# A change to a kernel

A Trainium2 kernel in raw Bass for eight cores. Each change is traced through the code before it is run; then its result is given, and at the end why.

## The inputs

From the reference program:

~~~python
D_MODEL = 1024
BATCH = 32
SEQ = 2048
DEPTH = 1
MIX_WIDTH = D_MODEL
POOL_WIDTH = MIX_WIDTH // 2
POOL_WINDOWS = (2, 4, 8, 16)
POOL_GROUPS = len(POOL_WINDOWS)
POOL_CH = POOL_WIDTH // POOL_GROUPS
SGU_WIDTH = MIX_WIDTH - POOL_WIDTH
SGU_HEADS = 4
SGU_HD = SGU_WIDTH // SGU_HEADS
CHUNK = 128
IN_COLS = POOL_WIDTH + 2 * SGU_WIDTH
D_FF = int(math.ceil((8 * D_MODEL / 3) / 256) * 256)
LN_EPS = 1e-5
DEEPNORM_ALPHA = float((2.0 * DEPTH) ** 0.25)
DEEPNORM_BETA = float((8.0 * DEPTH) ** -0.25)
kernel_name = "hybrid_pool_sgu_deepnorm_layer"
def setup_inputs(seed: int = 0) -> dict:
    key = jax.random.key(seed)
    ks = jax.random.split(key, 16)
    f32 = jnp.float32
    def nrm(k, shape, scale):
        return jax.random.normal(k, shape, f32) * scale
    return {
        "x": jax.random.normal(ks[0], (BATCH, SEQ, D_MODEL), f32),
        "w_in": nrm(ks[1], (DEPTH, D_MODEL, IN_COLS), D_MODEL ** -0.5),
        "pool_w": nrm(ks[2], (DEPTH, POOL_GROUPS, POOL_CH, POOL_CH), POOL_CH ** -0.5),
        "pool_scale": 1.0 + nrm(ks[3], (DEPTH, POOL_WIDTH), 0.1),
        "sgu_ln_g": 1.0 + nrm(ks[4], (DEPTH, SGU_WIDTH), 0.01),
        "sgu_ln_b": nrm(ks[5], (DEPTH, SGU_WIDTH), 0.01),
        "sgu_w": nrm(ks[6], (DEPTH, SGU_HEADS, CHUNK, CHUNK), CHUNK ** -0.5),
        "sgu_b": 1.0 + nrm(ks[7], (DEPTH, SGU_HEADS, CHUNK), 0.01),
        "w_out": nrm(ks[8], (DEPTH, MIX_WIDTH, D_MODEL), MIX_WIDTH ** -0.5 * DEEPNORM_BETA),
        "ln1_g": 1.0 + nrm(ks[9], (DEPTH, D_MODEL), 0.01),
        "ln1_b": nrm(ks[10], (DEPTH, D_MODEL), 0.01),
        "w_gate_up": nrm(ks[11], (DEPTH, D_MODEL, 2 * D_FF), D_MODEL ** -0.5),
        "w_down": nrm(ks[12], (DEPTH, D_FF, D_MODEL), D_FF ** -0.5 * DEEPNORM_BETA),
        "ln2_g": 1.0 + nrm(ks[13], (DEPTH, D_MODEL), 0.01),
        "ln2_b": nrm(ks[14], (DEPTH, D_MODEL), 0.01),
    }
~~~

## The kernel

This version passes the check below. Parts that the changes do not touch are left out, as marked.

~~~python
import numpy as np
from contextlib import ExitStack
import concourse.bass as bass
import concourse.mybir as mybir
from concourse.bass_utils import run_bass_kernel_spmd
F32 = mybir.dt.float32
F16 = mybir.dt.float16
AF = mybir.ActivationFunctionType
ALU = mybir.AluOpType
N_CORES = 8
D = 1024
SEQ = 2048
TOK = 4 * SEQ
T = 1024
NT = TOK // T
DFF = 2816
NJ = DFF // 128
NH = NJ // 2
ALPHA = float(2.0 ** 0.25)
EPS = 1e-5
WINDOWS = (2, 4, 8, 16)
class Once:
    def __init__(self, engine):
        self.engine = engine
        self.seen = {}
    def wait_ge(self, sem, value):
        if self.seen.get(sem.name, 0) < value:
            self.seen[sem.name] = value
            self.engine.wait_ge(sem, value)
SEMAPHORES = (
    "pv pp pu pt pg pgu pdn po pset "
    "av ap au at as1 as2 as4 al1 al2 aq az afold "
    "dws dpw dBsg dbs dba dzv dsc dyl dcw dM dg1 dg2 ds1 da2 dm2 da1 dm1 dT dsum ddn das dnm1 dnm2 "
    "dx1 dy1 dx2 dy2 do dpr "
    "qset qhalo qpad qv1 qv2 qa1 qb1 qc1 qa2 qb2 "
    "tident tsmall tsb twoutp twouts tnorm "
    "tx00 tx01 tx1 tw0 tw1 tw2 tw3 tw4 tw5 tsin tsout"
).split()
GATE_HEAD = ((1, 0), (2, 0), (1, 1), (2, 1), (6, 0), (6, 1), (5, 0), (7, 0), (1, 2), (3, 0), (4, 0), (2, 2),
             (5, 1), (7, 1), (6, 2), (3, 1), (4, 1))
GATE_STEP = ((1, 0), (5, 1), (2, 0), (7, 1), (6, 0), (3, 1), (4, 1))
GATE_UP = GATE_HEAD + tuple((p, c - d) for c in range(3, NJ + 1) for p, d in GATE_STEP if c - d < NJ)
GATE_UP_AT = {x: i + 1 for i, x in enumerate(GATE_UP)}
N_GU = len(GATE_UP)
GU_BLOCK = {1: 0, 2: 1, 6: 2, 5: 3, 7: 4, 4: 5, 3: 6}
GU_SIDE = {1: "B11", 2: "B21", 6: "T2", 5: "T1", 7: "T3", 4: "T4", 3: "B22"}
GU_SUM = {5: 1, 7: 2, 6: 3, 3: 4}
HB = {"B11": 0, "B21": 1, "B22": 2, "T1": 3, "T2": 4, "T3": 5, "T4": 6}
XB = (5, 6, 7, 4)
TR_BANKS = (6, 7, 0, 4, 1, 3, 2, 5)
YB = (0, 1, 2, 3)
PLAIN_BANKS = (5, 6, 7, 4, 0, 1, 2, 3)
KPARTS = ((0, 4), (4, 8), (8, 11))
KSPLIT = ((0, 2), (2, 4), (4, 6), (6, 8), (8, 10), (10, 11))
COVER = {0: (0, 1), 1: (1, 2, 3), 2: (3, 4, 5), 3: (5, 6)}
ENDS_ON = {0: 20, 1: 21, 2: 21, 3: 21, 4: 18, 5: 19, 6: 19}
IN_ORDER = (0, 1, 4, 5, 2, 3)
PREP_BUF = (0, 1, 2, 0, 1, 2, 0, 1, 0, 1, 0)
PREP_STEP = (0, 0, 3, 4, 5, 6, 7, 7, 8, 8, 9, 10, 11, 12, 13, 14, 16, 17, 18, 19, 20, 21)
def n_prep(q, k):
    return PREP_BUF[:k].count(q)
def n_gu(t, name, j):
    return t * N_GU + GATE_UP_AT[(name, j)]
def n_dn(t, phase, i):
    return (phase * 8 + i + 1) if t == 0 else 96 + 28 * (t - 1) + phase * 4 + i + 1
def n_plain(chunk):
    return 16 * ((1 if chunk % 6 == 5 else 2) + (2 if chunk >= 7 else 0))
def n_dd(t, i):
    return i + 1 if t == 0 else 16 + 28 * (t - 1) + i + 1
def n_q2(t, i):
    return 2 * t + i // 4 + 1 if t + 1 < NT or i < 4 else 2 * t + i - 2
def row_slot(t, b):
    return b if b >= 4 or t % 2 == 0 else 8 + b
def chunk_table():
    at, had = {}, [0] * 7
    def put(key, slot):
        had[slot] += 1
        at[key] = (slot, had[slot])
# ... lines 79 to 90 left out
CHUNK = chunk_table()
def build_nc():
    nc = bass.Bass("TRN2", target_bir_lowering=False)
    def din(name, shape):
        return nc.dram_tensor(name, list(shape), F32, kind="ExternalInput").ap()
# ... lines 96 to 114 left out
    w_dn_d = din("w_down", [NH, 128, 4, 512])
    ident_d = din("c_ident", [128, 128])
    cw_d = din("c_cw", [128, 4, 16])
    out_d = nc.dram_tensor("out", [TOK, D], F32, kind="ExternalOutput").ap()
    scr_gu = nc.dram_tensor("scr_gu", [NJ, 128, 3584], F16, kind="Internal").ap()
    scr_dn = nc.dram_tensor("scr_dn", [7, 128, NH * 512], F16, kind="Internal").ap()
    scr_in = nc.dram_tensor("scr_in", [6, 128, 2048], F16, kind="Internal").ap()
    scr_out = nc.dram_tensor("scr_out", [4, 128, 2048], F16, kind="Internal").ap()
    with ExitStack() as es:
        def sb(name, shape, dt):
            return es.enter_context(nc.sbuf_tensor("sb_" + name, list(shape), dt))
        aR = sb("a", [128, 2 * NJ * 512], F16)
        hT = sb("hT", [128, 7 * 2048], F16)
        H = sb("h", [128, 12, D], F32)
        M = sb("mix", [128, 8, T], F16)
        XS = sb("xs", [128, 8192], F16)
# ... lines 131 to 149 left out
        ps = es.enter_context(nc.psum_tensor("ps", [128, 8, 512], F32))
        S = {n: es.enter_context(nc.semaphore("s_" + n)) for n in SEMAPHORES}
        def several(name, n):
            return [es.enter_context(nc.semaphore(f"s_{name}{i}")) for i in range(n)]
# ... lines 154 to 157 left out
        t_row, t_store = several("row", 12), several("store", 12)
        t_x = several("x", 2)
        t_prep, t_preps = several("prep", 3), several("preps", 3)
        def fv(region, byte_lo, n):
            return region[:, byte_lo // 2: byte_lo // 2 + 2 * n].bitcast(F32)
        def hv(region, byte_lo, n):
            return region[:, byte_lo // 2: byte_lo // 2 + n]
        def rw(s, lo=0, hi=2048):
            return ring[:, s * 2048 + lo: s * 2048 + hi]
        def rk4(s):
            return rw(s).rearrange("p (k c) -> p k c", k=4)
        def rk8(s):
            return rw(s).rearrange("p (k c) -> p k c", k=8)
        def gblk(j, i, n=1):
            o = (j % 4) * 3584 + i * 512
            return ring[:, o: o + n * 512]
        Xh = [XS[:, half * 4096:(half + 1) * 4096].rearrange("p (k t) -> p k t", k=8) for half in range(2)]
        A_HALF = NJ * 1024
        A11, A12, A21, A22 = 0, NH * 1024, A_HALF, A_HALF + NH * 1024
        E1 = 12288
        XP_O, XP_W, Y_O = 12288, 1280, 8192
        U_O, Z_O = A_HALF + 14336, A_HALF + 6144
# ... lines 180 to 186 left out
        def hTv(n, k0=0, k1=4):
            return hT[:, HB[n] * 2048 + k0 * 512: HB[n] * 2048 + k1 * 512]
        def h_side(n):
            return hTv(n).rearrange("p (k t) -> p k t", k=4)
# ... lines 191 to 195 left out
        def col(r, c):
            return st[:, r, c:c + 1]
        def cols(r0, n, c):
            return st[:, r0:r0 + n, c:c + 1]
        def row1(t, b):
            return (t % 2) * 8 + b
# ... lines 202 to 206 left out
        def a1v(j):
            return hv(aR, j * 1024, 512)
        def a2v(j):
            return hv(aR, A_HALF + j * 1024, 512)
        def prep_v(q, i, n=1):
            if q == 2:
                return hv(aR, 15360 + i * 1024, n * 512)
            v = H[:, 2 * q:2 * q + 2, :].rearrange("p a c -> p (a c)").bitcast(F16)
            return v[:, i * 512:(i + n) * 512]
        def mixh(h, half):
            return M[:, 4 + h, half * 512:half * 512 + 512]
        def pe_program(e):
            w = Once(e)
            def group(bank, pairs, start=True, stop=True):
                n = len(pairs)
                for i, (lhsT, rhs) in enumerate(pairs):
                    ins = e.matmul(ps[:, bank, :], lhsT=lhsT, rhs=rhs, start=start and i == 0,
                                   stop=stop and i == n - 1, skip_group_check=True)
                return ins
            def in_slot(t, i):
                return 1 + i if t < 2 else CHUNK[("in", t, i)][0]
            def in_weights(t, i):
                if t < 2:
                    w.wait_ge(S[f"tw{IN_ORDER[i]}"], 16)
                else:
                    s, n = CHUNK[("in", t, i)]
                    w.wait_ge(t_chunk[s], 16 * n)
            def x_half(t, half):
                if t:
                    w.wait_ge(t_x[half], 16 * t)
                elif half:
                    w.wait_ge(S["tx1"], 16)
                else:
                    w.wait_ge(S["tx00"], 16)
                    w.wait_ge(S["tx01"], 16)
            def v_stage(t):
                sl = [rk4(in_slot(t, i)) for i in range(2)]
                def pairs(b, k0, k1):
                    o = (b % 4) * 128
                    return [(Xh[b // 4][:, k, o:o + 128], sl[k // 4][:, k % 4, :]) for k in range(k0, k1)]
# ... lines 247 to 255 left out
                for b in range(4 if t == 0 else 0, 8):
# ... lines 257 to 259 left out
                    if t:
                        w.wait_ge(S["do"], 16 * (t - 1) + 9 + b)
                    group(b, pairs(b, 0, 8)).then_inc(S["pv"], 1)
            def channel_group(t, i, c, half, bank):
                x_half(t, half)
                wv = rk8(in_slot(t, i))
                return group(bank, [(wv[:, k, c * 128:c * 128 + 128], Xh[half][:, k, :]) for k in range(8)])
            def p_stage(t):
                for q in range(8):
                    in_weights(t, 2 + q // 4)
                    w.wait_ge(S["av"], 8 * t + q + 1)
                    channel_group(t, 2 + q // 4, (q // 2) % 2, q % 2, q).then_inc(S["pp"], 1)
            def u_stage(t, c, banks, free):
                for half in range(2):
                    q = 2 * c + half
                    in_weights(t, 4 + c // 2)
                    w.wait_ge(S[free[half][0]], free[half][1])
                    channel_group(t, 4 + c // 2, c % 2, half, banks[half]).then_inc(S["pu"], 1)
            def transposes(t, half, banks, free):
                w.wait_ge(S["tident"], 16)
                w.wait_ge(S["az"], 8 * t + 4 * half + 4)
                for i, k in enumerate((0, 4, 1, 5, 2, 6, 3, 7)):
                    w.wait_ge(S[free[i][0]], free[i][1])
                    pv = ps[:, banks[i], :].bitcast(F16)
                    for q in range(4):
                        ins = e.transpose(pv[:, q * 128:(q + 1) * 128], z16[half * 4 + q][:, k * 128:(k + 1) * 128],
                                          ident[:])
                    ins.then_inc(S["pt"], 1)
            def in_stage(t):
                v_stage(t)
                p_stage(t)
                if t == 0:
                    for c in range(2):
                        u_stage(0, c, (2 * c, 2 * c + 1), [("ap", 2 * c + 1 + h) for h in range(2)])
                    setup()
                    u_stage(0, 2, (4, 5), (("afold", 8), ("afold", 1)))
                    u_stage(0, 3, (6, 7), (("afold", 2), ("afold", 3)))
                    return
                p = t - 1
                transposes(p, 0, range(8), [("ap", 8 * t + i + 1) for i in range(8)])
                for c in range(3):
                    u_stage(t, c, (2 * c, 2 * c + 1), [("at", 16 * p + 2 * c + 1 + h) for h in range(2)])
                transposes(p, 1, TR_BANKS, [("at", 16 * p + 7), ("at", 16 * p + 8)]
                           + [("au", 8 * t + i + 1) for i in TR_BANKS[2:]])
                u_stage(t, 3, (6, 7), [("at", 16 * p + 9 + h) for h in range(2)])
# ... lines 305 to 325 left out
            def gate(t, k, bank):
                half, h = k // 4, k % 4
                w.wait_ge(S["dzv"], 8 * t + 4 * half + 4)
                for q in range(4):
                    ins = e.matmul(ps[:, bank, q * 128:(q + 1) * 128],
                                   lhsT=zv[:, half * 4 + q, h * 128:(h + 1) * 128], rhs=wsT[:, h, :],
                                   start=True, stop=True, skip_group_check=True)
                ins.then_inc(S["pg"], 1)
# ... lines 334 to 407 left out
            def gate_up(t):
                k = 0
                for n, (name, j) in enumerate(GATE_UP):
                    product(t, name, j)
                    c = j if name in (1, 2, 6) else j + 1
                    if n >= len(GATE_HEAD) and name in (2, 3) and t + 1 < NT and k < 8:
                        bank = 5 + (7 - k) % 3
                        if k >= 3:
                            w.wait_ge(S["dg1"], 8 * (t + 1) + k - 2)
                        elif bank == 5:
                            w.wait_ge(S["at"], 16 * t + 16)
                        else:
                            w.wait_ge(S["au"], 8 * (t + 2))
                        gate(t + 1, k, bank)
                        k += 1
                    if c == NJ and t:
                        down(t, n - (N_GU - 4))
                    elif c == NJ:
                        plain_down(n - (N_GU - 4))
# ... lines 427 to 514 left out
        def act_program(e):
            w = Once(e)
            def gelu_v(t, b):
                w.wait_ge(S["pv"], 8 * t + b + 1)
                if b >= 4 or t:
                    w.wait_ge(S["dzv"], 8 * t + b - 3)
                e.activation(out=gv[b % 4], in_=ps[:, b, :], func=AF.Gelu).then_inc(S["av"], 1)
            def copy_p(t, q):
                g, half = q // 2, q % 2
                w.wait_ge(S["pp"], 8 * t + q + 1)
                e.activation(out=xp[:, g, 16 + half * 512:16 + half * 512 + 512], in_=ps[:, q, :],
                             func=AF.Copy).then_inc(S["ap"], 1)
            def gelu_u(t, q, bank):
                c, half = q // 2, q % 2
                w.wait_ge(S["pu"], 8 * t + q + 1)
                e.activation(out=uv[:, c, half * 512:half * 512 + 512], in_=ps[:, bank, :],
                             func=AF.Gelu).then_inc(S["au"], 1)
            def evict_transposes(t, half, i, bank):
                k = (0, 4, 1, 5, 2, 6, 3, 7)[i]
                n = ("B11", "T3")[half] if k < 4 else ("B21", "B22")[half]
                w.wait_ge(S["tsmall"], 16 * 9)
                w.wait_ge(S["pt"], 16 * t + 8 * half + i + 1)
                e.activation(out=hTv(n, k % 4, k % 4 + 1), in_=ps[:, bank, :].bitcast(F16)[:, 0:512], func=AF.Identity,
                             scale=g1T[:, k:k + 1], bias=b1T[:, k:k + 1]).then_inc(S["at"], 1)
            def square(slot, row, n):
                if n > 1:
                    w.wait_ge(S["aq"], n - 1)
                e.activation(out=junk[:], in_=H[:, slot, :], func=AF.Square, bias=col(row, 2),
                             accum_out=col(row, 3)).then_inc(S["aq"], 1)
            def square1(t, b):
                w.wait_ge(S["dnm1"], 8 * t + b + 1)
                square(row_slot(t, b), row1(t, b), 16 * t + b + 1)
            def square2(t, i):
                b = (4, 5, 6, 7, 0, 1, 2, 3)[i]
                w.wait_ge(S["dnm2"], 8 * t + i + 1)
                square(row_slot(t, b), 16 + b, 16 * t + 8 + i + 1)
            def normalise(t, b):
                r = row1(t, b)
                w.wait_ge(S["qc1"], 2 * t + b // 4 + 1)
                if b == 4:
                    w.wait_ge(S["tsout"], 16 * 4)
                e.activation(out=z16[b], in_=H[:, row_slot(t, b), :], func=AF.Identity, scale=col(r, 5),
                             bias=col(r, 6)).then_inc(S["az"], 1)
            def copy1(t, j):
                w.wait_ge(S["pgu"], n_gu(t, 1, j))
                if j == 0:
                    w.wait_ge(S["pu"], 8 * min(t + 2, NT))
                e.activation(out=s1[j % 2], in_=ps[:, j % 3, :], func=AF.Copy).then_inc(S["as1"], 1)
            def copy2(t, j):
                w.wait_ge(S["pgu"], n_gu(t, 6, j))
                if t or j > 1:
                    w.wait_ge(S["da1"], NJ * t + j - 1)
                e.activation(out=s2[j % 2], in_=ps[:, j % 3, :], func=AF.Copy).then_inc(S["as2"], 1)
            def copy4(t, j):
                w.wait_ge(S["pgu"], n_gu(t, 5, j))
                if t or j > 1:
                    w.wait_ge(S["da2"], NJ * t + j - 1)
                e.activation(out=s4[j % 2], in_=ps[:, j % 3, :], func=AF.Copy).then_inc(S["as4"], 1)
            def silu1(t, j):
                w.wait_ge(S["ds1"], NJ * t + j + 1)
                if t or j > 1:
                    w.wait_ge(S["dm1"], NJ * t + j - 1)
                e.activation(out=l1[j % 2], in_=s1[j % 2], func=AF.Silu).then_inc(S["al1"], 1)
            def silu2(t, j):
                w.wait_ge(S["pgu"], n_gu(t, 3, j))
                if t or j > 1:
                    w.wait_ge(S["dm2"], NJ * t + j - 1)
                e.activation(out=l2[j % 2], in_=ps[:, j % 3, :], func=AF.Silu).then_inc(S["al2"], 1)
            def gate_up(t):
                copy1(t, 0)
                copy1(t, 1)
                silu1(t, 0)
                silu1(t, 1)
                copy2(t, 0)
                copy2(t, 1)
                copy4(t, 0)
                copy1(t, 2)
                silu2(t, 0)
                silu1(t, 2)
                copy4(t, 1)
                copy2(t, 2)
                silu2(t, 1)
                for c in range(3, NJ + 1):
                    if c < NJ:
                        copy1(t, c)
                    copy4(t, c - 1)
                    if c < NJ:
                        silu1(t, c)
                        copy2(t, c)
                    silu2(t, c - 1)
            def in_stage(t):
                p = t - 1
                for b in range(8):
                    gelu_v(t, b)
                    if t and b >= 3:
                        normalise(p, b)
                for q in range(8):
                    copy_p(t, q)
                if t == 0:
                    for q in range(4):
                        gelu_u(0, q, q)
                    for i in range(8):
                        w.wait_ge(S["pset"], i + 2)
                        e.activation(out=fold[:, i * 512:(i + 1) * 512], in_=ps[:, (5 + i) % 8, :],
                                     func=AF.Copy).then_inc(S["afold"], 1)
                    for q in range(4, 8):
                        gelu_u(0, q, q)
                    return
                for i in range(8):
                    evict_transposes(p, 0, i, i)
                for q in range(6):
                    gelu_u(t, q, q)
                for i in range(8):
                    if i in (4, 6):
                        gelu_u(t, 4 + i // 2, 4 + i // 2)
                    evict_transposes(p, 1, i, TR_BANKS[i])
            def out_stage(t):
                if t:
                    for i in range(4, 8):
                        square2(t - 1, i)
                for b in range(4):
                    square1(t, b)
                for b in range(4 if t + 1 == NT else 3):
                    normalise(t, b)
                for b in range(4, 8):
                    square1(t, b)
# ... lines 641 to 661 left out
        def dve_program(e):
            w = Once(e)
            def tt(out, in0, in1, op):
                return e.tensor_tensor(out=out, in0=in0, in1=in1, op=op)
            def setup_early():
                w.wait_ge(S["tsmall"], 16 * 9)
                tt(wsT[:].rearrange("p h t -> p (h t)"), sguw32, mask32, ALU.mult).then_inc(S["dws"], 1)
                for g in range(4):
                    e.tensor_scalar(out=pw16[:, g * 128:(g + 1) * 128], in0=pw32[:, g * 128:(g + 1) * 128],
                                    scalar1=scaleT[:, g:g + 1], scalar2=1.0 / WINDOWS[g], op0=ALU.mult,
                                    op1=ALU.mult).then_inc(S["dpw"], 1)
            def setup_bias():
                w.wait_ge(S["pset"], 1)
                w.wait_ge(S["tsmall"], 16 * 9)
                tt(Bsg[:].rearrange("p h t -> p (h t)"), ps[:, 4, :], bs32, ALU.add).then_inc(S["dBsg"], 1)
            def v_stats(t, b):
                w.wait_ge(S["av"], 8 * t + b + 1)
                e.bn_stats(out=stv[:, b, 0:6], in_=gv[b % 4]).then_inc(S["dbs"], 1)
                w.wait_ge(S["dbs"], 8 * t + b + 1)
                e.bn_aggr(out=stv[:, b, 6:8], in_=stv[:, b, 0:6]).then_inc(S["dba"], 1)
            def v_normal(t, b):
                w.wait_ge(S["qv2"], 4 * t + b // 2 + 1)
                e.tensor_scalar(out=zv[:, b, :], in0=gv[b % 4], scalar1=stv[:, b, 6:7], scalar2=stv[:, b, 9:10],
                                op0=ALU.subtract, op1=ALU.mult).then_inc(S["dzv"], 1)
            def pool_scan(t, g):
                odd, win = t % 2, WINDOWS[g]
                w.wait_ge(S["ap"], 8 * t + 2 * g + 2)
                w.wait_ge(S["qpad"], 4 * t + g + 1)
                w.wait_ge(S["dM"], 4 * t + g)
                if odd:
                    w.wait_ge(S["dyl"], 4 * (t // 2) + g + 1)
                e.tensor_tensor_scan(out=yv, data0=xp[:, g, 16:1040], data1=xp[:, g, 16 - win:1040 - win],
                                     initial=ylast[:, g:g + 1] if odd else 0.0, op0=ALU.add,
                                     op1=ALU.subtract).then_inc(S["dsc"], 1)
                w.wait_ge(S["dsc"], 4 * t + g + 1)
                if not odd:
                    e.tensor_copy(out=ylast[:, g:g + 1], in_=yv[:, T - 1:T]).then_inc(S["dyl"], 1)
                    w.wait_ge(S["tsmall"], 16 * 9)
                    tt(yv[:, 0:16], yv[:, 0:16], cw[:, g, :], ALU.mult).then_inc(S["dcw"], 1)
            def pool_mix(t, g):
                if t % 2 == 0:
                    w.wait_ge(S["dcw"], 4 * (t // 2) + g + 1)
                e.scalar_tensor_tensor(out=M[:, g, :], in0=xp[:, g, 16:1040], scalar=-float(WINDOWS[g]), in1=yv,
                                       op0=ALU.mult, op1=ALU.add).then_inc(S["dM"], 1)
            def gate(t, k, bank):
                half, h = k // 4, k % 4
                w.wait_ge(S["dBsg"], 1)
                w.wait_ge(S["tsmall"], 16 * 9)
                w.wait_ge(S["pg"], 8 * t + k + 1)
                e.scalar_tensor_tensor(out=mixh(h, half).rearrange("p (q t) -> p q t", q=4),
                                       in0=ps[:, bank, :].rearrange("p (q t) -> p q t", q=4), scalar=sgT[:, h:h + 1],
                                       in1=Bsg[:, h:h + 1, :].broadcast_to([128, 4, 128]), op0=ALU.mult,
                                       op1=ALU.add).then_inc(S["dg1"], 1)
                w.wait_ge(S["dg1"], 8 * t + k + 1)
                w.wait_ge(S["au"], 8 * t + 2 * h + half + 1)
                tt(mixh(h, half), mixh(h, half), uv[:, h, half * 512:half * 512 + 512],
                   ALU.mult).then_inc(S["dg2"], 1)
            def mean1(t, b):
                r = row1(t, b)
                w.wait_ge(S["do"], 16 * t + 8 * (b // 4) + b % 4 + 5)
                e.tensor_scalar(out=col(r, 2), in0=col(r, 0), scalar1=col(r, 1), scalar2=-1.0 / D, op0=ALU.add,
                                op1=ALU.mult).then_inc(S["dnm1"], 1)
            def mean2(t, i):
                b = (4, 5, 6, 7, 0, 1, 2, 3)[i]
                if t == 0:
                    w.wait_ge(S["ddn"], 16)
                elif b >= 4:
                    w.wait_ge(S["ddn"], n_dd(t, 20 + b - 4))
                else:
                    w.wait_ge(S["ddn"], n_dd(t, 24 + b))
                e.tensor_scalar(out=col(16 + b, 2), in0=col(16 + b, 0), scalar1=col(16 + b, 1), scalar2=-1.0 / D,
                                op0=ALU.add, op1=ALU.mult).then_inc(S["dnm2"], 1)
            def gain1(t, b):
                hb, r = H[:, row_slot(t, b), :], row1(t, b)
                w.wait_ge(S["tnorm"], 16 * 4)
                w.wait_ge(S["az"], 8 * t + b + 1)
                e.scalar_tensor_tensor(out=hb, in0=hb, scalar=col(r, 2), in1=g1B[:], op0=ALU.add,
                                       op1=ALU.mult).then_inc(S["dx1"], 1)
            def shift1(t, b):
                hb, r = H[:, row_slot(t, b), :], row1(t, b)
                w.wait_ge(S["tnorm"], 16 * 4)
                w.wait_ge(S["dx1"], 8 * t + b + 1)
                e.scalar_tensor_tensor(out=hb, in0=hb, scalar=col(r, 5), in1=b1B[:], op0=ALU.mult,
                                       op1=ALU.add).then_inc(S["dy1"], 1)
            def gain2(t, i):
                b = (4, 5, 6, 7, 0, 1, 2, 3)[i]
                hb = H[:, row_slot(t, b), :]
                w.wait_ge(S["tnorm"], 16 * 4)
                w.wait_ge(S["aq"], 16 * t + 8 + i + 1)
                e.scalar_tensor_tensor(out=hb, in0=hb, scalar=col(16 + b, 2), in1=g2B[:], op0=ALU.add,
                                       op1=ALU.mult).then_inc(S["dx2"], 1)
            def shift2(t, i):
                b = (4, 5, 6, 7, 0, 1, 2, 3)[i]
                hb = H[:, row_slot(t, b), :]
                w.wait_ge(S["tnorm"], 16 * 4)
                w.wait_ge(S["qb2"], n_q2(t, i))
                w.wait_ge(S["dx2"], 8 * t + i + 1)
                e.scalar_tensor_tensor(out=hb, in0=hb, scalar=col(16 + b, 5), in1=b2B[:], op0=ALU.mult,
                                       op1=ALU.add).then_inc(S["dy2"], 1)
            def out_row(t, i):
                grp, dh, r = i // 8, (i // 4) % 2, i % 4
                b = grp * 4 + r
                s = row_slot(t, b)
                hh = H[:, s, dh * 512:(dh + 1) * 512]
                w.wait_ge(t_row[s], 16 * (t + 1 if b >= 4 else t // 2 + 1))
                w.wait_ge(S["po"], 16 * t + i + 1)
                rr = row1(t, b)
                e.scalar_tensor_tensor(out=hh, in0=hh, scalar=ALPHA, in1=ps[:, i % 8, :], op0=ALU.mult, op1=ALU.add,
                                       accum_out=st[:, rr, dh:dh + 1]).then_inc(S["do"], 1)
            def operand_sums(t, lo, hi):
                for n in range(lo, hi):
                    out, in0, in1, a, needs = (("T1", "T3", "B11", 0, 0), ("T2", "B22", "T1", 0, 1),
                                               ("T1", "T3", "B11", 2, 0), ("T2", "B22", "T1", 2, 3),
                                               ("T3", "B22", "T3", 0, 1), ("T4", "B21", "T2", 0, 2),
                                               ("T3", "B22", "T3", 2, 3), ("T4", "B21", "T2", 2, 4))[n]
                    w.wait_ge(S["at"], 16 * t + (12 if n < 2 else 16))
                    if needs:
                        w.wait_ge(S["dT"], 8 * t + needs)
                    tt(hTv(out, a, a + 2), hTv(in0, a, a + 2), hTv(in1, a, a + 2),
                       ALU.subtract).then_inc(S["dT"], 1)
            def weight_sums(j):
                s, n = j % 4, j * 4
                w.wait_ge(t_gup[s][0], 16 * (j // 4 + 1))
                w.wait_ge(t_gup[s][1], 16 * (j // 4 + 1))
                tt(gblk(j, 3), gblk(j, 6), gblk(j, 5), ALU.add).then_inc(S["dsum"], 1)
                tt(gblk(j, 4), gblk(j, 0), gblk(j, 6), ALU.subtract).then_inc(S["dsum"], 1)
                w.wait_ge(S["dsum"], n + 1)
                tt(gblk(j, 2), gblk(j, 3), gblk(j, 0), ALU.subtract).then_inc(S["dsum"], 1)
                w.wait_ge(S["dsum"], n + 3)
                tt(gblk(j, 6), gblk(j, 1), gblk(j, 2), ALU.subtract).then_inc(S["dsum"], 1)
            def add1(t, j):
                w.wait_ge(S["as1"], NJ * t + j + 1)
                w.wait_ge(S["pgu"], n_gu(t, 2, j))
                tt(s1[j % 2], ps[:, 4, :], s1[j % 2], ALU.add).then_inc(S["ds1"], 1)
            def add2(t, j):
                w.wait_ge(S["as4"], NJ * t + j + 1)
                w.wait_ge(S["pgu"], n_gu(t, 7, j))
                tt(a2v(j), ps[:, 3, :], s4[j % 2], ALU.add).then_inc(S["da2"], 1)
            def times2(t, j):
                w.wait_ge(S["da2"], NJ * t + j + 1)
                w.wait_ge(S["al2"], NJ * t + j + 1)
                tt(a2v(j), a2v(j), l2[j % 2], ALU.mult).then_inc(S["dm2"], 1)
            def add_and_times1(t, j):
                w.wait_ge(S["as2"], NJ * t + j + 1)
                w.wait_ge(S["pgu"], n_gu(t, 4, j))
                if j == 0 and t + 1 < NT:
                    w.wait_ge(S["qhalo"], 4 * ((t + 1) // 2 + 1))
                if t == 1 and j == 15:
                    w.wait_ge(t_preps[2], 16 * n_prep(2, NH))
                tt(a1v(j), ps[:, 3, :], s2[j % 2], ALU.add).then_inc(S["da1"], 1)
                w.wait_ge(S["da1"], NJ * t + j + 1)
                w.wait_ge(S["al1"], NJ * t + j + 1)
                tt(a1v(j), a1v(j), l1[j % 2], ALU.mult).then_inc(S["dm1"], 1)
            def prep(k, lo, hi):
                q = PREP_BUF[k]
                w.wait_ge(t_prep[q], 16 * n_prep(q, k + 1))
                for o in range(lo, hi):
                    out, in0, in1 = ((4, 3, 0), (5, 2, 4), (3, 2, 3), (6, 1, 5))[o]
                    if o:
                        w.wait_ge(S["dpr"], 4 * k + o)
                    tt(prep_v(q, out), prep_v(q, in0), prep_v(q, in1), ALU.subtract).then_inc(S["dpr"], 1)
            def aside(t, c, part):
                if t == 0 and part == 0 and 3 <= c < NJ - 1:
                    weight_sums(c + 1)
                if t + 1 < NT and 3 <= c < 7:
                    gate(t + 1, 2 * (c - 3) + part, 5 + (7 - 2 * (c - 3) - part) % 3)
                elif part and t and 7 <= c < 23:
                    (gain1 if (c - 7) % 2 == 0 else shift1)(t, (c - 7) // 2)
                if t == 1 and part == 0:
                    for half in range(2, 2 * NH):
                        if PREP_STEP[half] == c:
                            prep(half // 2, 2 * (half % 2), 2 * (half % 2) + 2)
            def gate_up(t):
                if t == 0:
                    weight_sums(0)
                    weight_sums(1)
                operand_sums(t, 0, 2)
                add1(t, 0)
                operand_sums(t, 2, 4)
                add1(t, 1)
                operand_sums(t, 4, 8)
                if t == 0:
                    weight_sums(2)
                add2(t, 0)
                times2(t, 0)
                add_and_times1(t, 0)
                add1(t, 2)
                add2(t, 1)
                if t == 0:
                    weight_sums(3)
                times2(t, 1)
                add_and_times1(t, 1)
                for c in range(3, NJ + 1):
                    aside(t, c, 0)
                    if c < NJ:
                        add1(t, c)
                    add2(t, c - 1)
                    aside(t, c, 1)
                    times2(t, c - 1)
                    add_and_times1(t, c - 1)
            def down_row(t, phase, i):
                b, dh, first, last, bank = ((i, 0, 1, 0, XB), (i, 0, 0, 1, YB), (4 + i, 0, 1, 0, XB), (4 + i, 1, 1, 0, YB),
                                            (4 + i, 1, 0, 1, XB), (4 + i, 0, 0, 1, YB), (i, 1, 1, 1, XB))[phase]
                hh = H[:, row_slot(t, b), dh * 512:(dh + 1) * 512]
                w.wait_ge(S["dy1"], 8 * t + b + 1)
                w.wait_ge(S["pdn"], n_dn(t, phase, i))
                if not first:
# ... lines 869 to 873 left out
            def down_plain_row(dh, b):
                hh = H[:, b, dh * 512:(dh + 1) * 512]
                w.wait_ge(S["dy1"], b + 1)
                w.wait_ge(S["pdn"], 8 * (6 * dh + 5) + b + 1)
                e.scalar_tensor_tensor(out=hh, in0=hh, scalar=ALPHA, in1=ps[:, PLAIN_BANKS[b], :], op0=ALU.mult,
                                       op1=ALU.add, accum_out=st[:, 16 + b, dh:dh + 1]).then_inc(S["ddn"], 1)
# ... lines 880 to 882 left out
                def v(region, o):
                    return hv(region, o + f0 * 1024, (f1 - f0) * 512)
# ... lines 885 to 956 left out
            def in_stage(t):
                for b in range(8):
                    v_stats(t, b)
                    if b % 2 == 1 and b > 1:
                        v_normal(t, b - 3)
                        v_normal(t, b - 2)
                    if t >= 2 and b in (5, 7):
                        shift2(t - 2, 4 + (b - 5) // 2)
                v_normal(t, 6)
                v_normal(t, 7)
                for i in range(6, 8):
                    if t >= 2:
                        shift2(t - 2, i)
                for g in range(4):
                    pool_scan(t, g)
                    pool_mix(t, g)
                    if t == 0 and g == 0:
                        setup_early()
                    if t == 0 and g == 1:
                        setup_bias()
                if t == 2:
                    prep(0, 0, 4)
            in_stage(0)
            for k in range(8):
                gate(0, k, k)
            out_stage(0)
            in_stage(1)
            for t in range(NT):
                gate_up(t)
                down(t)
                if t + 1 == NT:
                    for i in range(4):
                        shift2(t, i)
                    for i in range(4, 8):
                        mean2(t, i)
                    for i in range(4, 8):
                        gain2(t, i)
# ... lines 994 to 1001 left out
        def pool_program(e):
            w = Once(e)
            e.memset(nhalf[:], -0.5).then_inc(S["qset"], 1)
            def v_rstd(t, p):
                def c(i):
                    return stv[:, 2 * p:2 * p + 2, i:i + 1]
                w.wait_ge(S["dba"], 8 * t + 2 * p + 2)
                e.tensor_scalar(out=c(8), in0=c(7), scalar1=1.0, scalar2=EPS, op0=ALU.mult,
                                op1=ALU.add).then_inc(S["qv1"], 1)
                w.wait_ge(S["qset"], 1)
                w.wait_ge(S["qv1"], 4 * t + p + 1)
                e.tensor_tensor(out=c(9), in0=c(8), in1=nhalf[:, 0:2].rearrange("p (n o) -> p n o", o=1),
                                op=ALU.pow).then_inc(S["qv2"], 1)
            def norm1(t, grp):
                r, n = row1(t, 4 * grp), 2 * t + grp + 1
                w.wait_ge(S["aq"], 16 * t + 4 * grp + 4)
                e.tensor_scalar(out=cols(r, 4, 4), in0=cols(r, 4, 3), scalar1=1.0 / D, scalar2=EPS, op0=ALU.mult,
                                op1=ALU.add).then_inc(S["qa1"], 1)
                w.wait_ge(S["qa1"], n)
                e.tensor_tensor(out=cols(r, 4, 5), in0=cols(r, 4, 4),
                                in1=nhalf[:, 0:4].rearrange("p (n o) -> p n o", o=1), op=ALU.pow).then_inc(S["qb1"], 1)
                w.wait_ge(S["qb1"], n)
                e.tensor_tensor(out=cols(r, 4, 6), in0=cols(r, 4, 2), in1=cols(r, 4, 5),
                                op=ALU.mult).then_inc(S["qc1"], 1)
            def norm2(t, i, n):
                r = 16 + (4, 5, 6, 7, 0, 1, 2, 3)[i]
                done = n_q2(t, i + n - 1)
                w.wait_ge(S["aq"], 16 * t + 8 + i + n)
                e.tensor_scalar(out=cols(r, n, 4), in0=cols(r, n, 3), scalar1=1.0 / D, scalar2=EPS, op0=ALU.mult,
                                op1=ALU.add).then_inc(S["qa2"], 1)
                w.wait_ge(S["qa2"], done)
                e.tensor_tensor(out=cols(r, n, 5), in0=cols(r, n, 4),
                                in1=nhalf[:, 0:n].rearrange("p (n o) -> p n o", o=1), op=ALU.pow).then_inc(S["qb2"], 1)
            def pads(t, g):
                w.wait_ge(S["pp"], 8 * t + 2 * g + 1)
                if t % 2:
                    w.wait_ge(S["qhalo"], 4 * (t // 2) + g + 1)
                    e.tensor_copy(out=xp[:, g, 0:16], in_=halo[:, g, :]).then_inc(S["qpad"], 1)
                else:
                    e.memset(xp[:, g, 0:16], 0.0).then_inc(S["qpad"], 1)
                    w.wait_ge(S["ap"], 8 * t + 2 * g + 2)
                    e.tensor_copy(out=halo[:, g, :], in_=xp[:, g, 1024:1040]).then_inc(S["qhalo"], 1)
            def in_stage(t):
                for p in range(4):
                    v_rstd(t, p)
                for g in range(4):
                    pads(t, g)
            def load_x(t, half):
                if t > 1:
                    if t == 2:
                        w.wait_ge(S["pdn"], 8 * (4 + 4 * half) + 1)
                    else:
                        w.wait_ge(S["pdn"], n_dn(t - 2, 2 + 2 * half, 0))
                    w.wait_ge(S["dm1"], NJ * (t - 1))
                    w.wait_ge(S["dm2"], NJ * (t - 1))
                else:
                    w.wait_ge(S["pu"], 8)
                e.dma_start(out=XS[:, half * 4096:(half + 1) * 4096], in_=xT_d[t, half]).then_inc(t_x[half], 16)
            e.dma_start(out=rw(1), in_=w_in_d[0]).then_inc(S["tw0"], 16)
            e.dma_start(out=XS[:, 0:2048], in_=xT_d[0, 0, :, 0:2048]).then_inc(S["tx00"], 16)
            e.dma_start(out=rw(2), in_=w_in_d[1]).then_inc(S["tw1"], 16)
            e.dma_start(out=XS[:, 2048:4096], in_=xT_d[0, 0, :, 2048:4096]).then_inc(S["tx01"], 16)
            w.wait_ge(S["tw0"], 16)
            e.dma_start(out=XS[:, 4096:8192], in_=xT_d[0, 1]).then_inc(S["tx1"], 16)
            e.dma_start(out=rw(3), in_=w_in_d[4]).then_inc(S["tw4"], 16)
            w.wait_ge(S["tw1"], 16)
            e.dma_start(out=rw(4), in_=w_in_d[5]).then_inc(S["tw5"], 16)
            w.wait_ge(S["tx00"], 16)
            w.wait_ge(S["tx01"], 16)
            e.dma_start(out=rw(5), in_=w_in_d[2]).then_inc(S["tw2"], 16)
            e.dma_start(out=rw(6), in_=w_in_d[3]).then_inc(S["tw3"], 16)
            e.dma_start(out=sb16, in_=sbB_d).then_inc(S["tsb"], 16)
            e.dma_start(out=woutp.rearrange("p (g c) -> p g c", g=4), in_=w_outp_d).then_inc(S["twoutp"], 16)
            w.wait_ge(S["pv"], 1)
# ... lines 1076 to 1097 left out
            for chunk in range(12):
# ... lines 1099 to 1112 left out
                for k in range(k0, k1):
                    e.dma_start(out=rv[:, k - k0, :, :], in_=w_dn_d[k, :, 2 * dh:2 * dh + 2, :]).then_inc(t_plain[s], 16)
                if chunk == 11:
                    load_x(2, 0)
                    load_x(2, 1)
            for t in range(NT):
                if t:
                    if t + 2 < NT:
                        load_x(t + 2, 0)
                        load_x(t + 2, 1)
                norm2(t, 0, 4)
                if t + 1 == NT:
                    for i in range(4, 8):
                        norm2(t, i, 1)
                    break
                norm2(t, 4, 4)
                norm1(t + 1, 0)
                norm1(t + 1, 1)
                if t + 2 < NT:
                    in_stage(t + 2)
                if t == 0:
                    for k in range(NH):
                        q = PREP_BUF[k]
                        if k < 2:
                            w.wait_ge(t_store[2 * q], 16)
                            w.wait_ge(t_store[2 * q + 1], 16)
                        elif k == 2:
                            w.wait_ge(S["dM"], 4 * 3)
                        else:
                            w.wait_ge(t_preps[q], 16 * n_prep(q, k))
                        e.dma_start(out=prep_v(q, 0, 4), in_=w_dn_d[k].rearrange("p b c -> p (b c)")
                                    ).then_inc(t_prep[q], 16)
        def sp_program(e):
            w = Once(e)
            def load_rows(t, b):
                s = row_slot(t, b)
                if t == 0:
                    w.wait_ge(S["pp"], b + 1)
                elif b >= 4:
                    w.wait_ge(t_store[s], 16 * t)
                elif t == 1:
                    w.wait_ge(S["po"], 16)
                    w.wait_ge(S["tsout"], 16 * 4)
                else:
                    w.wait_ge(t_store[s], 16 * (t // 2))
                    if t == 2:
                        w.wait_ge(t_preps[0], 16 * n_prep(0, NH))
                        w.wait_ge(t_preps[1], 16 * n_prep(1, NH))
                r0 = t * T + b * 128
                e.dma_start(out=H[:, s, :], in_=x_d[r0:r0 + 128, :]).then_inc(t_row[s], 16)
            def store_rows(t, i):
                b = (4, 5, 6, 7, 0, 1, 2, 3)[i]
                s, r0 = row_slot(t, b), t * T + b * 128
                w.wait_ge(S["dy2"], 8 * t + i + 1)
                e.dma_start(out=out_d[r0:r0 + 128, :], in_=H[:, s, :]).then_inc(t_store[s], 16)
            def load_gate_up(t, j):
                s = j % 4
# ... lines 1170 to 1173 left out
                    for i in range(6):
                        if t + 1 < NT and CHUNK[("in", t + 1, i)][0] in COVER[s]:
                            name, n = (("pv", 8), ("pv", 8), ("pp", 4), ("pp", 8), ("pu", 4), ("pu", 8))[i]
                            w.wait_ge(S[name], 8 * (t + 1) + n)
                for q in range(2):
                    w.wait_ge(t_gus[s][q], 16 * (j // 4 + 1))
                    i, n = (0, 3) if q == 0 else (3, 4)
                    e.dma_start(out=gblk(j, i, n), in_=scr_gu[j, :, i * 512:(i + n) * 512]).then_inc(t_gu[s][q], 16)
            def store_gate_up(j):
                s = j % 4
                for q, i, n in ((0, 0, 3), (1, 3, 4)):
                    w.wait_ge(S["dsum"], j * 4 + 3 + q)
                    e.dma_start(out=scr_gu[j, :, i * 512:(i + n) * 512], in_=gblk(j, i, n)).then_inc(t_gus[s][q], 16)
            def store_prep(k):
                q = PREP_BUF[k]
                w.wait_ge(S["dpr"], 4 * k + 4)
                e.dma_start(out=scr_dn[:, :, k * 512:(k + 1) * 512].rearrange("i p c -> p i c"),
                            in_=prep_v(q, 0, 7).rearrange("p (i c) -> p i c", i=7)).then_inc(t_preps[q], 16)
            def load_down(t, n):
                s = (4 + n) % 7
                phase, c = n // 3, n % 3
                if n < 7:
                    w.wait_ge(S["pgu"], n_gu(t, 4, ENDS_ON[s]))
                else:
                    w.wait_ge(S["pdn"], n_dn(t, (n - 7) // 3, 3))
                k0, k1 = KPARTS[c]
                if t == 1:
                    for q in range(3):
                        w.wait_ge(t_preps[q], 16 * n_prep(q, k1))
                e.dma_start(out=rw(s, 0, (k1 - k0) * 512),
                            in_=scr_dn[(0, 1, 5, 3, 4, 6, 2)[phase], :, k0 * 512:k1 * 512]).then_inc(t_chunk[s], 16)
            def load_out(t, n):
                s = CHUNK[("out", t, n)][0]
                if t == 1:
                    w.wait_ge(S["pdn"], 8 * (5 + n) + 8)
                else:
                    w.wait_ge(S["pdn"], n_dn(t - 1, (14 + n) // 3, 3))
                w.wait_ge(S["tsout"], 16 * 4)
                e.dma_start(out=rw(s), in_=scr_out[n]).then_inc(t_chunk[s], 16)
            def load_in(t, n):
                s = CHUNK[("in", t, n)][0]
                if n >= 3:
                    w.wait_ge(S["po"], 16 * (t - 1) + (12, 12, 16)[n - 3])
                elif t == 2:
                    w.wait_ge(S["pdn"], 8 * (9 + n) + 8)
                else:
                    w.wait_ge(S["pdn"], n_dn(t - 2, 6, 3))
                w.wait_ge(S["tsin"], 16 * 6)
                e.dma_start(out=rw(s), in_=scr_in[IN_ORDER[n]]).then_inc(t_chunk[s], 16)
# ... lines 1223 to 1241 left out
            w.wait_ge(S["pv"], 10)
            for dst, src in ((g1B, g1B_d), (b1B, b1B_d), (g2B, g2B_d), (b2B, b2B_d)):
                e.dma_start(out=dst[:], in_=src).then_inc(S["tnorm"], 16)
            for t in range(NT):
                for j in range(NJ):
                    if t:
                        load_gate_up(t, j)
                    if t == 0:
                        store_gate_up(j)
                    if j in (8, 9, 10, 11) and t + 1 < NT and t != 1:
                        load_rows(t + 1, j - 8)
                    if t and j < 4:
                        store_rows(t - 1, 4 + j)
                    if t == 1:
                        for k in range(9):
                            if max(PREP_STEP[2 * k + 1], 1) + 3 == j:
                                store_prep(k)
                if t == 1:
                    store_prep(9)
                    load_down(1, 0)
                    load_down(1, 1)
                    store_prep(10)
                    for n in range(2, 4):
                        load_down(1, n)
                    for b in range(4):
                        load_rows(2, b)
                if t:
                    for n in range(4 if t == 1 else 0, 21):
                        load_down(t, n)
                if t + 1 == NT:
                    break
# ... lines 1273 to 1286 left out
            for s in range(12):
                w.wait_ge(t_store[s], 16 * (NT if 4 <= s < 8 else NT // 2))
        with nc.Block() as block:
            @block.sync
            def _(e):
                sp_program(e)
            @block.scalar
            def _(e):
                act_program(e)
            @block.vector
            def _(e):
                dve_program(e)
            @block.gpsimd
            def _(e):
                pool_program(e)
            @block.tensor
            def _(e):
                pe_program(e)
    return nc
def _constants():
    c = {}
    c["c_ident"] = np.eye(128, dtype=np.float32)
    mask = (np.arange(128)[:, None] <= np.arange(128)[None, :]).astype(np.float32)
    c["c_maskT"] = np.ascontiguousarray(np.broadcast_to(mask[:, None, :], (128, 4, 128)))
    cw = np.ones((4, 16), np.float32)
    for g, w in enumerate(WINDOWS):
        n = np.minimum(np.arange(16) + 1, w)
        cw[g] = w / n
    c["c_cw"] = np.ascontiguousarray(np.broadcast_to(cw[None], (128, 4, 16))).astype(np.float32)
    return c
def _bcast(v, n=128):
    v = np.asarray(v, dtype=np.float32).reshape(1, -1)
    return np.ascontiguousarray(np.broadcast_to(v, (n, v.shape[1])))
_NC_CACHE = {}
# ... lines 1321 to 1364 left out
~~~

## The check

Each version is built for the chip and then run in the instruction-level simulator with its race detector on. The run must end, and the outputs must be finite and agree with the reference within bounds. A version can fail by a data race, a semaphore race, a deadlock, NaN or inf, wrong values, a read of memory that it has not written, or a refusal by the build. The simulator fills memory that was never written with NaN and refuses most reads of bytes that still belong to an earlier tile. The race detector takes semaphore waits and drains, with what follows from them, as order. Queue order serves between TensorE's matmuls and transposes, except in the row-tile case below; on another engine it does not order a compute instruction's write after an earlier compute instruction's read, whatever the distance. It also counts as data races, when nothing orders them, two engines on one PSUM bank and 32-partition quadrant, reads included; two matmuls from different row tiles of one tiling mode into one bank and quadrant; and two Pool instructions in which different Q7 cores both read or both write the same 16 partitions, the cores being counted from each operand's start partition. A wait on an engine's compute instruction covers its earlier compute instructions. Most reads of SBUF or PSUM bytes last written under another tensor's name are refused, padding included.

## Change 1, to the kernel above

~~~diff
--- before.py
+++ after.py
@@ -31,8 +31,8 @@
     "pv pp pu pt pg pgu pdn po pset "
     "av ap au at as1 as2 as4 al1 al2 aq az afold "
     "dws dpw dBsg dbs dba dzv dsc dyl dcw dM dg1 dg2 ds1 da2 dm2 da1 dm1 dT dsum ddn das dnm1 dnm2 "
-    "dx1 dy1 dx2 dy2 do dpr "
-    "qset qhalo qpad qv1 qv2 qa1 qb1 qc1 qa2 qb2 "
+    "dx1 dy1 dx2 dy2 do "
+    "qset qhalo qpad qv1 qv2 qa1 qb1 qc1 qa2 qb2 qpr "
     "tident tsmall tsb twoutp twouts tnorm "
     "tx00 tx01 tx1 tw0 tw1 tw2 tw3 tw4 tw5 tsin tsout"
 ).split()
@@ -56,7 +56,7 @@
 ENDS_ON = {0: 20, 1: 21, 2: 21, 3: 21, 4: 18, 5: 19, 6: 19}
 IN_ORDER = (0, 1, 4, 5, 2, 3)
 PREP_BUF = (0, 1, 2, 0, 1, 2, 0, 1, 0, 1, 0)
-PREP_STEP = (0, 0, 3, 4, 5, 6, 7, 7, 8, 8, 9, 10, 11, 12, 13, 14, 16, 17, 18, 19, 20, 21)
+PREP_AT = (3, 5, 7, 9, 11, 13, 15, 17, 19)
 def n_prep(q, k):
     return PREP_BUF[:k].count(q)
 def n_gu(t, name, j):
@@ -812,14 +812,6 @@
                 w.wait_ge(S["da1"], NJ * t + j + 1)
                 w.wait_ge(S["al1"], NJ * t + j + 1)
                 tt(a1v(j), a1v(j), l1[j % 2], ALU.mult).then_inc(S["dm1"], 1)
-            def prep(k, lo, hi):
-                q = PREP_BUF[k]
-                w.wait_ge(t_prep[q], 16 * n_prep(q, k + 1))
-                for o in range(lo, hi):
-                    out, in0, in1 = ((4, 3, 0), (5, 2, 4), (3, 2, 3), (6, 1, 5))[o]
-                    if o:
-                        w.wait_ge(S["dpr"], 4 * k + o)
-                    tt(prep_v(q, out), prep_v(q, in0), prep_v(q, in1), ALU.subtract).then_inc(S["dpr"], 1)
             def aside(t, c, part):
                 if t == 0 and part == 0 and 3 <= c < NJ - 1:
                     weight_sums(c + 1)
@@ -827,10 +819,6 @@
                     gate(t + 1, 2 * (c - 3) + part, 5 + (7 - 2 * (c - 3) - part) % 3)
                 elif part and t and 7 <= c < 23:
                     (gain1 if (c - 7) % 2 == 0 else shift1)(t, (c - 7) // 2)
-                if t == 1 and part == 0:
-                    for half in range(2, 2 * NH):
-                        if PREP_STEP[half] == c:
-                            prep(half // 2, 2 * (half % 2), 2 * (half % 2) + 2)
             def gate_up(t):
                 if t == 0:
                     weight_sums(0)
@@ -974,8 +962,6 @@
                         setup_early()
                     if t == 0 and g == 1:
                         setup_bias()
-                if t == 2:
-                    prep(0, 0, 4)
             in_stage(0)
             for k in range(8):
                 gate(0, k, k)
@@ -1057,6 +1043,24 @@
                 else:
                     w.wait_ge(S["pu"], 8)
                 e.dma_start(out=XS[:, half * 4096:(half + 1) * 4096], in_=xT_d[t, half]).then_inc(t_x[half], 16)
+            def load_prep(k):
+                q = PREP_BUF[k]
+                if k < 2:
+                    w.wait_ge(t_store[2 * q], 16)
+                    w.wait_ge(t_store[2 * q + 1], 16)
+                elif k == 2:
+                    w.wait_ge(S["dM"], 4 * 3)
+                else:
+                    w.wait_ge(t_preps[q], 16 * n_prep(q, k))
+                e.dma_start(out=prep_v(q, 0, 4), in_=w_dn_d[k].rearrange("p b c -> p (b c)")).then_inc(t_prep[q], 16)
+            def sums_prep(k):
+                q = PREP_BUF[k]
+                w.wait_ge(t_prep[q], 16 * n_prep(q, k + 1))
+                for o, (out, in0, in1) in enumerate(((4, 3, 0), (5, 2, 4), (3, 2, 3), (6, 1, 5))):
+                    if o:
+                        w.wait_ge(S["qpr"], 4 * k + o)
+                    e.tensor_tensor(out=prep_v(q, out), in0=prep_v(q, in0), in1=prep_v(q, in1),
+                                    op=ALU.subtract).then_inc(S["qpr"], 1)
             e.dma_start(out=rw(1), in_=w_in_d[0]).then_inc(S["tw0"], 16)
             e.dma_start(out=XS[:, 0:2048], in_=xT_d[0, 0, :, 0:2048]).then_inc(S["tx00"], 16)
             e.dma_start(out=rw(2), in_=w_in_d[1]).then_inc(S["tw1"], 16)
@@ -1131,17 +1135,12 @@
                 if t + 2 < NT:
                     in_stage(t + 2)
                 if t == 0:
+                    for k in range(3):
+                        load_prep(k)
                     for k in range(NH):
-                        q = PREP_BUF[k]
-                        if k < 2:
-                            w.wait_ge(t_store[2 * q], 16)
-                            w.wait_ge(t_store[2 * q + 1], 16)
-                        elif k == 2:
-                            w.wait_ge(S["dM"], 4 * 3)
-                        else:
-                            w.wait_ge(t_preps[q], 16 * n_prep(q, k))
-                        e.dma_start(out=prep_v(q, 0, 4), in_=w_dn_d[k].rearrange("p b c -> p (b c)")
-                                    ).then_inc(t_prep[q], 16)
+                        sums_prep(k)
+                        if k + 3 < NH:
+                            load_prep(k + 3)
         def sp_program(e):
             w = Once(e)
             def load_rows(t, b):
@@ -1186,7 +1185,7 @@
                     e.dma_start(out=scr_gu[j, :, i * 512:(i + n) * 512], in_=gblk(j, i, n)).then_inc(t_gus[s][q], 16)
             def store_prep(k):
                 q = PREP_BUF[k]
-                w.wait_ge(S["dpr"], 4 * k + 4)
+                w.wait_ge(S["qpr"], 4 * k + 4)
                 e.dma_start(out=scr_dn[:, :, k * 512:(k + 1) * 512].rearrange("i p c -> p i c"),
                             in_=prep_v(q, 0, 7).rearrange("p (i c) -> p i c", i=7)).then_inc(t_preps[q], 16)
             def load_down(t, n):
@@ -1254,7 +1253,7 @@
                         store_rows(t - 1, 4 + j)
                     if t == 1:
                         for k in range(9):
-                            if max(PREP_STEP[2 * k + 1], 1) + 3 == j:
+                            if PREP_AT[k] == j:
                                 store_prep(k)
                 if t == 1:
                     store_prep(9)
~~~

### Trace

1. The diff, in its order.
   - `SEMAPHORES`: `dpr` goes, `qpr` comes; the count is unchanged.
   - `PREP_STEP` (22 entries) is replaced by `PREP_AT = (3, 5, 7, 9, 11, 13, 15, 17, 19)`.
   - DVE: `prep(k, lo, hi)` is removed, with its waits on `t_prep[q]` and `dpr`.
   - DVE: the calls of `prep` in `aside` (t=1) and in `in_stage` (t=2) are removed.
   - Pool: `load_prep(k)` and `sums_prep(k)` are added; they touch `prep_v(q, ...)`, `t_prep`, `t_preps`, `qpr`.
   - Pool at `t == 0`: the load loop becomes three loads, then `sums_prep(k)` followed by `load_prep(k + 3)`.
   - SP: `store_prep` waits on `qpr` instead of `dpr`.
   - SP: the trigger for `store_prep(k)` becomes `PREP_AT[k] == j`.

2. Semaphore names. `S["qpr"]` is used in `sums_prep` and `store_prep`, and the name is in the list. No printed line still uses `dpr` or `PREP_STEP`. Each `sums_prep(k)` adds 4 to `qpr`, so after block k it is 4k+4, the value that `store_prep(k)` waits for.

3. Legality of the new operands. `e.tensor_tensor(out=prep_v(q, out), ..., op=ALU.subtract)` runs on GpSimd with fp16 SBUF views, 512 elements over 128 partitions. Buffers 0 and 1 are `H` slots 0-1 and 2-3 viewed as F16; buffer 2 is in `aR`. None is PSUM, which the Trainium skill's GPSIMD page says that engine cannot touch. All operands start at partition 0, so each Q7 core stays on its own 16 partitions.

4. Order inside one `sums_prep`. The steps are 4=3-0, 5=2-4, 3=2-3, 6=1-5. Does step 2 overwrite block 3 while step 0 still reads it? `w.wait_ge(S["qpr"], 4 * k + o)` makes step o wait until step o-1 has finished, and with it the earlier ones. For k=0 the waits are 1, 2, 3; for k=5 they are 21, 22, 23. Step 0 of a block waits on the load of that block through `t_prep[q]`. Closed by those waits.

5. First loads. `load_prep(0)` waits `t_store[0]` and `t_store[1]` at 16, `load_prep(1)` waits `t_store[2]` and `t_store[3]`. These are posted by `store_rows(0, 4 + j)` on SP at t=1, j=0..3, for b=0..3. `store_prep(0)` is now triggered at j=3 instead of 4. Within j=3 the code has `store_rows(t - 1, 4 + j)` before the `for k in range(9)` loop, so the fourth row store is issued before SP blocks on `qpr >= 4`. `load_prep(2)` waits `dM >= 12`, the end of the pooling of tile 2 on DVE, which comes before `gate_up(1)` work there. These three loads can therefore be issued, and `sums_prep(0)` can run.

6. The DVE neighbour of buffer 2. It spans bytes 15360 to 22528 of `aR`, which is `a1v(15)` to `a1v(21)`. `if t == 1 and j == 15: w.wait_ge(t_preps[2], 16 * n_prep(2, NH))` asks for 2*16 = 32, the stores of k=2 and k=5. That wait stays. SP issues `store_prep(5)` at j=13, so the DVE wait at 15 is met as long as SP reaches that point.

7. The Pool loop by hand, with `PREP_BUF = (0, 1, 2, 0, 1, 2, 0, 1, 0, 1, 0)`. Before the loop, k=0, 1, 2 are loaded.
   - Trip 0: `sums_prep(0)` brings `qpr` to 4. `load_prep(3)`: q=0, `n_prep(0, 3)` = 1, waits `t_preps[0] >= 16`, the store of block 0 (SP j=3). Met.
   - Trip 1: `qpr` 8. `load_prep(4)`: q=1, `n_prep(1, 4)` = 1, the store of block 1 (j=5). Met.
   - Trip 2: `qpr` 12. `load_prep(5)`: q=2, `n_prep(2, 5)` = 1, the store of block 2 (j=7). Met.
   - Trip 3: `qpr` 16. `load_prep(6)`: q=0, `PREP_BUF[:6]` holds 0 at positions 0 and 3, so the wait is 32, the store of block 3 (j=9). Met.
   - Trip 4: `qpr` 20. `load_prep(7)`: q=1, positions 1 and 4, wait 32, the store of block 4 (j=11). Met.
   - Trip 5: `qpr` 24. `load_prep(8)`: q=0, `PREP_BUF[:8]` holds 0 at positions 0, 3 and 6, so `n_prep(0, 8)` = 3 and the wait is `t_preps[0] >= 48`.

8. Who posts the third 16 to `t_preps[0]`? Only `store_prep` increments it in the printed lines, once per block in buffer 0: blocks 0, 3, 6, 8, 10. The third is block 6. `store_prep(6)` first waits `S["qpr"] >= 4 * 6 + 4` = 28. At this point `qpr` is 24. The next four increments come from `sums_prep(6)`, which is trip 6 of the same Pool loop, behind the blocked `load_prep(8)` in Pool's program order. The three-ahead distance suits the period-3 start of `PREP_BUF`, but block 8 reuses block 6's buffer only two blocks later.

9. Could the wait be skipped? `Once` drops a wait only when the same engine already waited for at least that value on that semaphore. Pool's earlier waits on `t_preps[0]` were 16 and 32, so 48 is really issued. Could another engine raise `qpr`? Only `sums_prep` increments it in the printed code, and it is called only from this loop. Could the DMA be passed over by the next instruction? The wait stands in Pool's sequence ahead of `sums_prep(6)`, so Pool holds there. The cycle is closed: Pool waits for SP's store of block 6, which waits for Pool's sums of block 6.

10. How the rest stops. SP reaches `store_prep(6)` at t=1, j=15, and blocks. `load_gate_up(1, 16)` and later are not issued, so PE cannot complete tile 1's blocks from 16 on, and ACT and DVE run dry behind it. Pool's `load_x(3, ...)` and `norm2(1, ...)` never come. Part of `load_gate_up` is left out, but nothing in it can raise `qpr`.

11. Old order as a comparison. Before the change the sums ran on DVE, so Pool waiting in `load_prep(8)` did not hold back block 6's sums; `dpr` reached 28 independently. The same wait value was harmless there.

12. Remaining places. The removed DVE wait on `t_prep` protected the DVE sums and, through `dpr`, SP's store of the loaded blocks; `sums_prep` now makes the same wait on Pool. `load_rows(2, b)` still waits `t_preps[0]` and `t_preps[1]` at their totals (5*16 and 4*16) before it reuses `H` slots 0-3. No race is visible in the printed lines before the stop.

13. Weighing. The wait on 48 in `load_prep(8)` is reached on every schedule, with no dependence on timing, and nothing in the printed lines can satisfy it. The forecast is a deadlock in tile 1, Pool against SP over block 6.

Verdict before the run: it deadlocks (chance of passing: 2 in 100).

### Result

The version deadlocked.

~~~text
DeadlockException: Deadlock detected!
simulate(): machine quiescent with 5 timeline(s) still parked — deadlock:
  Core 0: PL waits for SP, SP waits for PL.
  Core 0: PL is stuck at I-11070 (EventSemaphore, just before kernel.py:1055): s_preps0 (Sem244) is 32 and must be >= 48. SP I-327 (DMACopy, kernel.py:1189) would add 16, but comes 1 instruction after I-326, where SP is stuck; 2 more instructions would add to it.
  Core 0: SP is stuck at I-326 (EventSemaphore, just before kernel.py:1189): s_qpr (Sem159) is 24 and must be >= 28. PL I-11073 (TensorTensor, kernel.py:1062) would add 1, but comes 3 instructions after I-11070, where PL is stuck; 19 more instructions would add to it.
  Core 0: PE is stuck at I-14493 (EventSemaphore, just before kernel.py:223): s_gu0_0 (Sem191) is 64 and must be >= 80. SP I-330 (DMACopy, kernel.py:1180) would add 16, but comes 4 instructions after I-326, where SP is stuck; 37 more instructions would add to it.
  Core 0: ACT is stuck at I-2134 (EventSemaphore, just before kernel.py:562): s_pgu (Sem105) is 262 and must be >= 263. PE I-14498 (Matmult, kernel.py:223) would add 1, but comes 5 instructions after I-14493, where PE is stuck; 969 more instructions would add to it.
  Core 0: DVE is stuck at I-6277 (EventSemaphore, just before kernel.py:665): s_as1 (Sem113) is 38 and must be >= 39. ACT I-2135 (Activation, kernel.py:562) would add 1, but comes 1 instruction after I-2134, where ACT is stuck; 137 more instructions would add to it.
~~~

## Trying a fix

Steps 7 to 9 found it. `s_preps0` at 32, needing 48, is `load_prep(8)` awaiting block 6's store; `s_qpr` at 24, needing 28, is `store_prep(6)` awaiting `sums_prep(6)`, behind Pool's wait. Loads 8 to 10 must follow sums 6 to 8, two blocks ahead.

~~~diff
--- before.py
+++ after.py
@@ -1140,6 +1140,8 @@
                     for k in range(NH):
                         sums_prep(k)
-                        if k + 3 < NH:
+                        if k < 5:
                             load_prep(k + 3)
+                        elif 6 <= k < 9:
+                            load_prep(k + 2)
         def sp_program(e):
             w = Once(e)
~~~

Loads 3 to 7 follow sums 0 to 4; loads 8, 9 and 10 follow sums 6, 7 and 8. Each awaited store then needs only finished sums, and SP issues it at j=15, 17 or 19. Semaphore totals and buffers are unchanged. The later `qpr` waits also cover Pool's halo reads before buffer 2 is overwritten. The remaining risk is a hidden race or a left-out wait in late tile 1, so passing is likely. Chance of passing: 91 in 100.

The patched version passed the check.

The run confirms that the build, the race detector and the output check accept the patched version; it was not run on a chip. The patch cures the cycle: `load_prep(8)`, `load_prep(9)` and `load_prep(10)` now follow the sums that their awaited stores need. It gives up the three-ahead distance for those blocks, which Pool's program order could not keep. The sums stay on Pool, and no printed line needs the same mend. Two sentences before the run need limits. The stores at j=15, 17 and 19 are those that loads 8, 9 and 10 await. No `qpr` wait stands before `load_prep(2)`, the first overwrite of buffer 2: that load waits for `dM` at 12, and behind it stands DVE's wait for `qpad` at 12, which covers Pool's halo reads of groups 0 to 2. The `qpr` waits cover all four halo reads only before the writes of the sums and of `load_prep(5)`. Where those reads lie in buffer 2 rests on left-out lines.

## Why change 1 failed

The rule comes from the code: an engine's program holds at its wait, so the store that a load awaits may depend only on sums placed earlier in Pool's program. In the kernel before the change the sums ran on DVE and raised `dpr`, so a wait on Pool held back none of the sums that the awaited store needed. A chip would hang too, since the Trainium skill's hang page names unsatisfiable semaphore waits as a cause; not run there.

The trace in hindsight. The forecast was right. Step 8 decided it, and step 9 closed the cycle by showing that `Once` does not drop the wait and that no other printed line raises `qpr`. Both hold. Step 10's remark on `load_gate_up` rested partly on left-out lines; the message confirms that PE waits on `s_gu0_0`. Step 12's view that no race shows in the remaining places was not settled by the failing run, which stopped first; the patched version ran to the end with no race reported.

To carry over. When work moves onto the engine that also issues the buffer loads, check for each load that the store its wait needs depends on no work that comes after the wait in that engine's program, using the actual buffer reuse distance along the whole table.
